# A change to a kernel

A Trainium2 kernel in Tile. Each change is traced through the code before it is run; then its result is given, and at the end why.

## The inputs

From the reference program:

~~~python
D_MODEL = 2048
BATCH = 1
SEQ = 256
DEPTH = 2
CHUNK = 64
N_A = DEPTH // 2
N_B = DEPTH - N_A
GDN_HEADS = 16
GDN_DK = 128
GDN_DV = 128
GDN_CONV = 4
GDN_QK_DIM = GDN_HEADS * GDN_DK
GDN_V_DIM = GDN_HEADS * GDN_DV
GDN_IN_DIM = 2 * GDN_QK_DIM + 2 * GDN_V_DIM + 2 * GDN_HEADS
DIFF_HEADS = 8
DIFF_DH = 128
DIFF_QK_DIM = DIFF_HEADS * 2 * DIFF_DH
DIFF_V_DIM = DIFF_HEADS * 2 * DIFF_DH
Q_BLOCK = 128
D_FF = 5632
FFN_CONV = 3
EPS = 1e-6
kernel_name = 'yoco_gdn_diffattn_convffn_trunk'
_drawn_inputs = setup_inputs
def setup_inputs(seed: int = 0) -> dict:
    key = jax.random.key(seed)
    ks = jax.random.split(key, 24)
    f32 = jnp.float32
    def dense(k, shape, fan_in):
        return jax.random.normal(k, shape, f32) * (fan_in ** -0.5)
    def gain(k, shape):
        return 1.0 + 0.02 * jax.random.normal(k, shape, f32)
    dt = jnp.exp(jax.random.uniform(ks[9], (N_A, GDN_HEADS), f32, math.log(1e-3), math.log(1e-1)))
    return {
        'x': jax.random.normal(ks[0], (BATCH, SEQ, D_MODEL), f32),
        'norm_mix_pre': gain(ks[1], (DEPTH, D_MODEL)),
        'norm_mix_post': gain(ks[2], (DEPTH, D_MODEL)),
        'norm_ffn_pre': gain(ks[3], (DEPTH, D_MODEL)),
        'norm_ffn_post': gain(ks[4], (DEPTH, D_MODEL)),
        'gdn_w_in': dense(ks[5], (N_A, D_MODEL, GDN_IN_DIM), D_MODEL),
        'gdn_conv_w': dense(ks[6], (N_A, GDN_CONV, 2 * GDN_QK_DIM + GDN_V_DIM), GDN_CONV),
        'gdn_a_log': jnp.log(jax.random.uniform(ks[7], (N_A, GDN_HEADS), f32, 1.0, 16.0)),
        'gdn_dt_bias': dt + jnp.log(-jnp.expm1(-dt)),
        'gdn_norm_w': gain(ks[8], (N_A, GDN_DV)),
        'gdn_w_out': dense(ks[10], (N_A, GDN_V_DIM, D_MODEL), GDN_V_DIM),
        'kv_norm_w': gain(ks[11], (D_MODEL,)),
        'w_kv': dense(ks[12], (D_MODEL, DIFF_QK_DIM + DIFF_V_DIM), D_MODEL),
        'diff_w_q': dense(ks[13], (N_B, D_MODEL, DIFF_QK_DIM), D_MODEL),
        'diff_lq1': 0.1 * jax.random.normal(ks[14], (N_B, DIFF_DH), f32),
        'diff_lk1': 0.1 * jax.random.normal(ks[15], (N_B, DIFF_DH), f32),
        'diff_lq2': 0.1 * jax.random.normal(ks[16], (N_B, DIFF_DH), f32),
        'diff_lk2': 0.1 * jax.random.normal(ks[17], (N_B, DIFF_DH), f32),
        'diff_subln_w': gain(ks[18], (N_B, 2 * DIFF_DH)),
        'diff_w_o': dense(ks[19], (N_B, DIFF_V_DIM, D_MODEL), DIFF_V_DIM),
        'ffn_w_up': dense(ks[20], (DEPTH, D_MODEL, 2 * D_FF), D_MODEL),
        'ffn_conv_w': dense(ks[21], (DEPTH, FFN_CONV, D_FF), FFN_CONV),
        'ffn_conv_b': 0.01 * jax.random.normal(ks[22], (DEPTH, D_FF), f32),
        'ffn_w_down': dense(ks[23], (DEPTH, D_FF, D_MODEL), D_FF),
    }
def setup_inputs(seed=0):
    import zlib
    import numpy as np
    out = dict(_drawn_inputs(seed))
    spreads = {}
    factors = {'norm_ffn_post': 3.147,
     'kv_norm_w': 13.01,
     'diff_subln_w': 41.512,
     'ffn_conv_b': 6.321,
     'diff_lq1': 2.889,
     'diff_lk1': 2.897}
    for name, (base, spread) in spreads.items():
        noise = np.random.default_rng([zlib.crc32(name.encode()), seed]).standard_normal(out[name].shape)
        drawn = base * np.exp(spread * noise) if base else spread * noise
        out[name] = __import__('jax').numpy.asarray(drawn.astype(out[name].dtype))
    for name, factor in factors.items():
        out[name] = (out[name] * factor).astype(out[name].dtype)
    return out
~~~

## The kernel

This version passes the check below. Parts that the changes do not touch are left out, as marked.

~~~python
import math
import numpy as np
import concourse.bass as bass
import concourse.tile as tile
from concourse import mybir
F32 = mybir.dt.float32
BF16 = mybir.dt.bfloat16
F32R = mybir.dt.float32r
AF = mybir.ActivationFunctionType
ALU = mybir.AluOpType
AX = mybir.AxisListType
P = 128
D = 2048
S = 256
KD = D // P
NH = 16
DFF = 5632
NF = DFF // P
AH = 8
EPS = 1e-6
RAW, HI, LO = 4, 4, 4
LAG = 1
AHEAD = 5
FLIP = 3
WARM = 8
# ... lines 26 to 33 stand in the diff
DRAM = bass.MemoryType.DRAM
def trunk(tc, a, out):
    nc = tc.nc
    with (
        tc.tile_pool(name="const", bufs=1) as cst,
        tc.tile_pool(name="stream", bufs=1) as stp,
        tc.tile_pool(name="big", bufs=15) as bigp,
# ... lines 41 to 43 left out
        tc.tile_pool(name="ax", bufs=4, space=PSUM) as axp,
# ... lines 45 to 47 left out
class Lazy:
    def __init__(self, trunk, name):
        self.trunk, self.name, self.tiles = trunk, name, {}
# ... lines 51 to 54 left out
class Blocks:
    def __init__(self, w, at):
        self.w, self.at = w, at
    def __getitem__(self, i):
        nb, kg = i
        c, k = self.at + 4 * nb, kg * 2 % 8
        return self.w[c:c + 4, kg // 4, :, k * P:(k + 2) * P].rearrange("c p w -> p c w")
class Split:
    def __init__(self, trunk, nk, name):
        self.trunk, self.name, self.nk, self.tiles = trunk, name, nk, {}
    def both(self, k):
        i = k // 4
        if i not in self.tiles:
            self.tiles[i] = self.trunk.q(f"{self.name}_{i}", F32R)
        b = (k % 4) * 512
        return self.tiles[i][:, b:b + 512]
    def hi(self, k):
        return self.both(k)[:, 0:256]
    def lo(self, k):
        return self.both(k)[:, 256:512]
# ... lines 75 to 86 stand in the diff
        return [self.q(f"{name}_{i}", dtype) for i in range(n)]
    def split(self, nk, name):
        return Split(self, nk, name)
    def ax(self, name):
        return self.axp.tile([P, 512], F32, tag="ax", name=name)
    def mm(self, name):
        return self.mmp.tile([P, 512], F32, tag="mm", name=name)
    def t(self, shape, name, tag, bufs=2, dtype=F32):
        return self.tmp.tile(shape, dtype, tag=tag, name=name, bufs=bufs)
    def constants(self):
        nc, cst, a = self.nc, self.cst, self.a
        self.ident = cst.tile([P, P], F32, name="ident")
# ... lines 99 to 139 left out
        self.subw = cst.tile([P, 2], F32, name="subw")
        nc.vector.tensor_scalar(self.subw, self.c["gates"][:, 2:4], 1.0 - LAMBDA_INIT, None, op0=ALU.mult)
    def rsqrt(self, dst, src, scale):
        nc = self.nc
        n = dst.free_size()
        nc.gpsimd.tensor_scalar(dst, src, scale, EPS, op0=ALU.mult, op1=ALU.add)
        nc.gpsimd.tensor_tensor(dst, dst, self.nhalf[:, :n], op=ALU.pow)
    def after_halves(self, n, fn):
        self.due.append([n, fn])
    def raw(self, src, name):
        raw = self.stp.tile([P, 1024], F32, tag="raw", bufs=RAW, name=f"raw_{name}")
# ... lines 151 to 153 left out
    def half(self, src, name, apart=False):
# ... lines 155 to 159 left out
        self.due = [d for d in self.due if d[0] >= 0]
        cut = 2 if self.ahead else 1
        raw = self.ahead.pop(0) if self.ahead else self.raw(src, name)
        if apart:
            x = self.q(f"held_{name}", F32R)
            hi, lo = x[:, 0:1024], x[:, 1024:2048]
        else:
            hi = self.stp.tile([P, 1024], F32R, tag="hi", bufs=HI, name=f"hi_{name}")
            lo = self.stp.tile([P, 1024], F32R, tag="lo", bufs=LO, name=f"lo_{name}")
# ... lines 169 to 173 left out
    def wstat(self, srcs, xT, name, early=0):
        nc = self.nc
        ps = [self.mm(f"ps_{name}_{i}") for i in range(len(srcs))]
        for hf in range(2):
            parts = [self.half(src[hf], f"{name}_{i}_{hf}") for i, src in enumerate(srcs)]
            ks = range(hf * 8, hf * 8 + 8)
            todo = [(k, tt) for tt in range(2) for k in ks if k < early] + [(k, None) for k in ks if k >= early]
            for k, tt in todo:
                w = slice(k % 8 * P, (k % 8 + 1) * P)
                for o, (hi, lo) in zip(ps, parts):
                    x, to = xT.both(k), o
                    if tt is not None:
                        x, to = (y.rearrange("p (a t) -> p a t", a=2)[:, :, tt * P:(tt + 1) * P] for y in (x, to))
                        lx, lt = x[:, 0, :], to[:, 1, :]
                    else:
# ... lines 189 to 201 stand in the diff
    def add_halves(self, dst, ps, name, rows=slice(0, P), scaled=True):
        nc = self.nc
        c = self.t([P, S], f"c_{name}", "c256")
        nc.scalar.copy(c[rows], ps[rows, 256:512])
        nc.vector.tensor_tensor(dst, ps[rows, 0:256], c[rows], op=ALU.add)
        if scaled:
            nc.vector.tensor_tensor(dst, dst, self.rb[rows], op=ALU.mult)
    def xstat(self, src, nk, xT, evac, name, ahead=0):
        for nb in range(4):
            ps = [self.mm(f"ps_{name}_{nb}_{tt}") for tt in range(2)]
            n = nk // 2
            late = ahead if nb == 3 else 0
# ... lines 214 to 233 left out
        for nb in range(4):
# ... lines 235 to 243 left out
    def xstat_piece(self, ps, xT, tt, held, nk, blocks=False):
        nc = self.nc
        for kg, (hi, lo) in held:
            for kk in range(2):
# ... lines 248 to 253 left out
                xh, xl = xT.lhs(k, tt)
# ... lines 255 to 257 left out
    def square(self, tt, q):
        junk = self.t([P, 512], "jk", "junk", dtype=BF16)
# ... lines 260 to 265 stand in the diff
    def pair(self, name):
        return [self.ax(f"{name}_{i}") for i in range(2)]
    def enter_first(self):
        wi, xT, name, keep = self.entry
# ... lines 270 to 285 left out
    def enter(self):
        nc = self.nc
        wi, xT, name, keep = self.entry
# ... lines 289 to 291 left out
            def first(i):
                if i < 4 and i * 4 >= split:
                    quads[i] = self.pair(f"tr_{name}_{i}")
                    for j in range(4):
                        self.flip(quads[i][j % 2], j // 2 * S, i * 4 + j, 0)
# ... lines 297 to 337 left out
        for tt in range(2):
# ... lines 339 to 341 left out
        self.rb = self.t([P, S], f"rb_{name}", "rb", bufs=1)
        nc.vector.tensor_copy(self.rb, pb[:, 0:256])
    def put(self, xT, k, src, wi, tt=None):
        nc = self.nc
        w = self.c["cols"][:, wi, k:k + 1]
        hi, lo = xT.hi(k), xT.lo(k)
        if tt is not None:
            hi, lo = (x[:, tt * P:(tt + 1) * P] for x in (hi, lo))
        nc.scalar.activation(hi, src, AF.Copy, scale=w)
        nc.vector.scalar_tensor_tensor(lo, src, w, hi.bitcast(F32), op0=ALU.mult, op1=ALU.subtract)
# ... lines 352 to 354 left out
        self.after_halves(WP_AFTER, lambda wp=self.wp: self.nc.sync.dma_start(wp, self.a["post"][which:which + 1, :].partition_broadcast(P)))
# ... lines 356 to 358 left out
        junk = self.t([P, 512], f"jp_{nb}_{tt}", "junk", dtype=BF16)
        nc.scalar.activation(junk, ps, AF.Square, accum_out=self.ssp[:, tt, nb:nb + 1])
# ... lines 361 to 378 left out
    def gdn(self):
# ... lines 380 to 383 left out
        xT = self.split(KD, "xT_in")
        first = [a["w_in"][64], a["w_in"][16], a["w_in"][17]]
        def load(q):
            sl = slice(q * 512, (q + 1) * 512)
# ... lines 388 to 390 left out
        for _ in range(WARM):
            nc.tensor.matmul(warm[:, 0:P], self.ones, self.ones, start=True, stop=True)
        self.ahead = [self.raw(None, f"first{i}") for i in range(3)]
# ... lines 394 to 403 left out
        gate, *ks = self.wstat(first, xT, "in")
        ma1 = self.qs(4, "ma1")
        ma2 = self.qs(2, "ma2")
        szt = self.qs(2, "sz")
# ... lines 408 to 450 stand in the diff
        units = self.q("units")
        pt = self.ax("cT_ps")
        nc.tensor.transpose(pt[0:32, 0:P], cc.rearrange("p a h -> p (a h)"), self.ident)
        cT = self.t([32, P], "cT", "jq")
        nc.vector.tensor_copy(cT, pt[0:32, 0:P])
        fl = lambda x: x.rearrange("p a h -> p (a h)")
        for p in range(2):
# ... lines 458 to 501 stand in the diff
    def key_products(self, h, K, MA1, MA2, g):
        nc = self.nc
        k, m1, m2 = K[h], MA1[h], MA2[h]
        pp = self.ax(f"kk_{h}")
        nc.tensor.matmul(pp[:, 0:S], k[:, 0:P], k, start=True, stop=True)
        nc.tensor.matmul(pp[:, S:384], k[:, P:S], k[:, P:S], start=True, stop=True)
        for p, at in ((0, 0), (1, S)):
            junk = self.t([P, P], f"jd{h}", "jd")
# ... lines 510 to 529 stand in the diff
        self.add_halves(s, ps, f"qkv{ct}")
        w = self.c["gconv"]
        y = self.t([P, S], f"y{ct}", "y256")
        nc.scalar.activation(y, s, AF.Copy, scale=w[:, ct, 3:4])
        for j in (1, 2, 3):
            nc.vector.scalar_tensor_tensor(y[:, j:S], s[:, 0:S - j], w[:, ct, 3 - j:4 - j], y[:, j:S], op0=ALU.mult, op1=ALU.add)
        nc.scalar.activation(dst, y, AF.Silu)
    def gates_and_decays(self, ps, ma1, ma2, szt):
# ... lines 538 to 540 left out
        after, upto = szt[0][:, 1024:1152], szt[0][:, 1152:1280]
# ... lines 542 to 549 left out
        w1, w2, ee, z = (szt[0][:, i * S:(i + 1) * S] for i in range(4))
        bg = self.t([P, S], "ba_bg", "y256")
        nc.gpsimd.memset(bg, 0.0)
        B = slice(0, 16)
        nc.scalar.activation(bg[B], s[B], AF.Exp, scale=-1.0)
        nc.vector.tensor_scalar(bg[B], bg[B], 1.0, None, op0=ALU.add)
# ... lines 556 to 562 stand in the diff
        nc.vector.tensor_tensor(w1[A], w1[A], xa[A], op=ALU.min)
        nc.scalar.activation(ee[A], w1[A], AF.Exp)
        nc.scalar.activation(nA[A], g[A, 1:2], AF.Exp)
        nc.vector.tensor_scalar(w1[A], ee[A], 1.0, None, op0=ALU.add)
        nc.scalar.activation(w2[A], w1[A], AF.Ln)
        nc.vector.tensor_scalar(w1[A], w1[A], -1.0, None, op0=ALU.add)
        nc.vector.tensor_scalar(z[A], w1[A], 0.0, None, op0=ALU.is_equal)
        nc.vector.tensor_tensor(w1[A], w1[A], z[A], op=ALU.add)
        nc.vector.tensor_tensor(w2[A], w2[A], z[A], op=ALU.add)
        nc.vector.reciprocal(w1[A], w1[A])
        nc.vector.tensor_tensor(w2[A], w2[A], w1[A], op=ALU.mult)
# ... lines 574 to 586 stand in the diff
                o = (q % 2) * 1024 + p * 512
                m = szt[1][:, o:o + 512].rearrange("p (h i) -> p h i", h=4)
                nc.vector.tensor_tensor(
                    m, upto.unsqueeze(1).to_broadcast([P, 4, P]),
                    bgT[:, p, 32 + q * 4:36 + q * 4].unsqueeze(2).to_broadcast([P, 4, P]), op=ALU.mult)
                gm.append(m)
# ... lines 593 to 600 left out
            m1 = ma1[q].rearrange("p (h a i) -> p h a i", h=4, a=2)[:, :, 1, :]
            m2 = ma2[q // 2].rearrange("p (h a i) -> p h a i", h=8, a=2)[:, (q % 2) * 4:(q % 2) * 4 + 4, 1, :]
            nc.scalar.activation(m1[:, :, 0:P], v(d1), AF.Exp)
            nc.scalar.activation(m2, v(d2), AF.Exp)
            for j in range(4):
                h = q * 4 + j
# ... lines 607 to 613 stand in the diff
            m = ms[grp * 4 // n].rearrange("p (h a i) -> p h a i", h=n, a=2)
            h0 = grp * 4 % n
            for b in range(4):
                bs = slice(b * 32, (b + 1) * 32)
                u = (p * 4 + b) * NH + grp * 4
                self.nc.gpsimd.dma_start(self.um[u:u + 4].rearrange("h j i -> j h i"), m[bs, h0:h0 + 4, 0, bs])
    def eliminate(self, cT, T128, room):
        nc, um, uc, ut, un = self.nc, self.um, self.uc, self.ut, self.un
# ... lines 622 to 630 left out
        nc.gpsimd.tensor_tensor(m, m, cu.unsqueeze(1).to_broadcast([P, 32, 32]), op=ALU.mult)
        for k in range(31):
            n, w = 31 - k, k + 1
            pr = self.t([P, n, w], f"pr{k}", "junk")
            nc.gpsimd.tensor_tensor(
                pr, m[:, k, k + 1:32].unsqueeze(2).to_broadcast([P, n, w]),
                tu[:, k, 0:w].unsqueeze(1).to_broadcast([P, n, w]), op=ALU.mult)
            nc.gpsimd.tensor_tensor(tu[:, k + 1:32, 0:w], tu[:, k + 1:32, 0:w], pr, op=ALU.subtract)
# ... lines 639 to 743 stand in the diff
        self.enter()
        w = self.c["fconv"]
        hT = self.split(NF, f"hT{l}")
        tiles = self.wstats(a[f"w_up{l}"], xT, SIDE, f"up{l}")
        for f in range(NF):
            s = self.t([P, S], f"gs{l}_{f}", "s256")
            self.add_halves(s, next(tiles), f"g{l}_{f}")
            y = self.t([P, S], f"gy{l}_{f}", "y256")
            nc.vector.tensor_scalar(y, s, w[:, l, f, 2:3], w[:, l, f, 3:4], op0=ALU.mult, op1=ALU.add)
# ... lines 753 to 759 stand in the diff
            nc.vector.tensor_tensor(hT.lo(f), u, hT.hi(f).bitcast(F32), op=ALU.subtract)
        self.begin_post(1 + 2 * l, f"f{l}")
        if l == 0:
            self.entry = (2, self.split(KD, "xT_q"), "at", Lazy(self, "hT_kv"))
        self.xstat(a[f"w_dn{l}"], NF, hT, self.evac_post, f"d{l}", ahead=AHEAD)
    def attention(self):
# ... lines 766 to 769 left out
        kq = [kqt[c // 4][:, (c % 4) * 512:(c % 4 + 1) * 512].rearrange("p (a t) -> p a t", a=2) for c in range(2 * AH)]
        for c, ps in enumerate(self.wstats(a["w_q"], xq, SIDE, "aq")):
            self.add_halves(kq[c][:, 1, :], ps, f"aq{c}")
        xkv = self.split(KD, "xT_kv")
        for k in range(KD):
# ... lines 775 to 792 stand in the diff
        self.xstat(a["w_o"], KD, oT, self.evac_post, "ao", ahead=AHEAD)
    def weights_of(self, h, kq, aT):
# ... lines 795 to 805 stand in the diff
            mx = self.t([P, 2], f"mx{c}", "mx2")
            pr = self.t([P, 384], f"pr{c}", "xx", bufs=3)
            for i, sl in enumerate(parts):
                nc.vector.tensor_reduce(mx[:, i:i + 1], s[:, sl], axis=AX.X, op=ALU.max, negate=True)
            for i, sl in enumerate(parts):
                nc.scalar.activation(pr[:, sl], s[:, sl], AF.Exp, bias=mx[:, i:i + 1], accum_out=rs[:, m, i:i + 1])
# ... lines 812 to 853 stand in the diff
        self.h = self.resp.tile([P, 2, D], F32, name="h")
        self.gdn()
        self.ffn(0)
        self.attention()
        self.last = True
        self.ffn(1)
        for tt in range(2):
            for q in range(4):
                if tt == 1:
                    self.update(1, q * 512, 512)
                sl = slice(q * 512, (q + 1) * 512)
# ... lines 865 to 873 left out
def _layout(i):
    f = np.float32
    w_in = np.zeros((D, 65 * P), f)
# ... lines 877 to 879 left out
    cols = np.zeros((P, 6, KD), f)
# ... lines 881 to 930 left out
~~~

## The check

Each version is built for the chip and then run in the instruction-level simulator with its race detector on. The run must end, and the outputs must be finite and agree with the reference within bounds. A version can fail by a data race, a semaphore race, a deadlock, NaN or inf, wrong values, a read of memory that it has not written, or a refusal by the build. The simulator fills memory that was never written with NaN and refuses most reads of bytes that still belong to an earlier tile. Tile gives a tile its slot at its first write; tiles of one tag take their slots in the order in which the code first writes them, while other ready work may be reordered; a deadlock over slots is found when the kernel is built.

## Change 1, to the kernel above

~~~diff
--- before.py
+++ after.py
@@ -26,8 +26,7 @@
 EARLY = 8
 SIDE = 2
 WP_AFTER = 7
-KEY_LAG, MERGE_AT, HOME_AT = 8, 11, 8
-SMALL = 4
+BACK_AT, HOME_AT = 11, 8
 NEG = -1.0e30
 LAMBDA_INIT = 0.8 - 0.6 * math.exp(-0.3)
 PSUM = bass.MemoryType.PSUM
@@ -75,12 +74,67 @@
     def lhs(self, k, tt):
         x = self.both(k)
         return x[:, tt * P:(tt + 1) * P], x[:, 256 + tt * P:256 + (tt + 1) * P]
+class Heads:
+    DEPTH = 6
+    def __init__(self, trunk, MA1, MA2, T128, negc, rb, rq, SZ, oT, room):
+        self.k, self.nc = trunk, trunk.nc
+        self.MA1, self.MA2, self.T128, self.negc, self.rb, self.rq = MA1, MA2, T128, negc, rb, rq
+        self.SZ, self.oT, self.room = SZ, oT, room
+        self.under_way = [None] * self.DEPTH
+    def step(self, new):
+        self.under_way = [{"h": new[0], "vT": new[1]} if new else None] + self.under_way[:-1]
+        at = [x for x in enumerate(self.under_way) if x[1]]
+        if not at:
+            return
+        ps = [self.k.ax(f"px{at[0][1]['h']}_{i}") for i in range(3)]
+        room = [ps[0][:, 0:256], ps[0][:, 256:384], ps[0][:, 384:512], ps[1][:, 256:384], ps[1][:, 0:256], ps[2][:, 0:256]]
+        for i, x in reversed(at):
+            (self.turn, self.first, self.across, self.second, self.outputs, self.finish)[i](x, room[i])
+    def turn(self, x, c):
+        nc, h = self.nc, x["h"]
+        x["vs"], x["x"] = self.room[h % 4], self.room[4 + h % 4]
+        for p in range(2):
+            nc.tensor.transpose(c[:, p * P:(p + 1) * P], x["vT"][:, p * P:(p + 1) * P], self.k.ident)
+        for p in range(2):
+            nc.vector.tensor_scalar(x["vs"][:, p, :], c[:, p * P:(p + 1) * P], self.rb[:, p, h:h + 1], None, op0=ALU.mult)
+    def first(self, x, c):
+        self.nc.tensor.matmul(c, self.T128[0][:, x["h"], :], x["vs"][:, 0, :], start=True, stop=True)
+        self.nc.scalar.copy(x["x"][:, 0, :], c)
+    def across(self, x, c):
+        h, v = x["h"], x["vs"][:, 1, :]
+        self.nc.tensor.matmul(c, self.MA1[h][:, 0, P:S], x["x"][:, 0, :], start=True, stop=True)
+        self.nc.vector.scalar_tensor_tensor(v, c, self.negc[:, 1, h:h + 1], v, op0=ALU.mult, op1=ALU.add)
+    def second(self, x, c):
+        self.nc.tensor.matmul(c, self.T128[1][:, x["h"], :], x["vs"][:, 1, :], start=True, stop=True)
+        self.nc.scalar.copy(x["x"][:, 1, :], c)
+    def outputs(self, x, c):
+        nc, k, h = self.nc, self.k, x["h"]
+        po = [c[:, p * P:(p + 1) * P] for p in range(2)]
+        nc.tensor.matmul(po[0], self.MA1[h][:, 1, 0:P], x["x"][:, 0, :], start=True, stop=True)
+        nc.tensor.matmul(po[1], self.MA1[h][:, 1, P:S], x["x"][:, 0, :], start=True, stop=False)
+        nc.tensor.matmul(po[1], self.MA2[h][:, 1, :], x["x"][:, 1, :], start=False, stop=True)
+        ss = k.t([P, 2], f"os{h}", "os2", bufs=4)
+        ro = k.t([P, 2], f"or{h}", "or2", bufs=4)
+        on = x["on"] = k.t([P, 2, P], f"on{h}", "on")
+        for p in range(2):
+            nc.scalar.activation(on[:, p, :], po[p], AF.Square, scale=self.rq[:, p, h:h + 1], accum_out=ss[:, p:p + 1])
+        k.rsqrt(ro, ss, 1.0 / P)
+        nc.gpsimd.tensor_tensor(ro, ro, self.rq[:, :, h], op=ALU.mult)
+        for p in range(2):
+            nc.vector.scalar_tensor_tensor(on[:, p, :], po[p], ro[:, p:p + 1], self.SZ[h][p], op0=ALU.mult, op1=ALU.mult)
+    def finish(self, x, c):
+        nc, h, w = self.nc, x["h"], self.k.c["cols"][:, 4, 0:1]
+        for p in range(2):
+            nc.tensor.transpose(c[:, p * P:(p + 1) * P], x["on"][:, p, :], self.k.ident)
+        hi, lo = self.oT.hi(h), self.oT.lo(h)
+        nc.scalar.activation(hi, c, AF.Copy, scale=w)
+        nc.vector.scalar_tensor_tensor(lo, c, w, hi.bitcast(F32), op0=ALU.mult, op1=ALU.subtract)
 class Trunk:
     def __init__(self, nc, tc, a, out, cst, stp, bigp, resp, tmp, mmp, axp, scr):
         self.nc, self.tc, self.a, self.out = nc, tc, a, out
         self.cst, self.stp, self.bigp, self.resp, self.tmp = cst, stp, bigp, resp, tmp
         self.mmp, self.axp, self.scr = mmp, axp, scr
-        self.due, self.ahead, self.side = [], [], []
+        self.due, self.ahead = [], []
     def q(self, name, dtype=F32):
         return self.bigp.tile([P, 2048], dtype, tag="R", name=name)
     def qs(self, n, name, dtype=F32):
@@ -189,13 +243,9 @@
                         lx, lt = xT.hi(k), o[:, 256:512]
                     nc.tensor.matmul(to, hi[:, w], x, start=(k == 0 and tt != 1), stop=False)
                     nc.tensor.matmul(lt, lo[:, w], lx, start=False, stop=(k == KD - 1))
-                self.beside()
         return ps
-    def beside(self):
-        if self.side:
-            self.side.pop(0)()
-    def wstats(self, srcs, xT, first, name):
-        for o in self.wstat([srcs[i] for i in range(first)], xT, f"{name}_f", EARLY):
+    def wstats(self, srcs, xT, first, name, early=EARLY):
+        for o in self.wstat([srcs[i] for i in range(first)], xT, f"{name}_f", early):
             yield o
         for i in range(first, srcs.shape[0]):
             yield self.wstat([srcs[i]], xT, f"{name}_{i}")[0]
@@ -260,6 +310,8 @@
         self.nc.scalar.activation(junk, self.h[:, tt, q * 512:(q + 1) * 512], AF.Square, accum_out=self.ssh[:, tt, q:q + 1])
     def flip(self, ps, at, k, tt):
         self.nc.tensor.transpose(ps[:, at:at + P], self.h[:, tt, k * P:(k + 1) * P], self.ident)
+    def pe_in_order(self):
+        return self.tc.manual_schedule(engines={mybir.EngineType.PE})
     def in_order(self):
         E = mybir.EngineType
         return self.tc.manual_schedule(engines={E.PE, E.DVE, E.Activation})
@@ -408,43 +460,42 @@
         MA1 = [ma1[h // 4].rearrange("p (h a i) -> p h a i", h=4, a=2)[:, h % 4] for h in range(NH)]
         MA2 = [ma2[h // 8].rearrange("p (h a i) -> p h a i", h=8, a=2)[:, h % 8] for h in range(NH)]
         SZ = [[szt[tt][:, h * P:(h + 1) * P] for tt in range(2)] for h in range(NH)]
-        beta = self.gates_and_decays(gate, ma1, ma2, szt)
+        with self.pe_in_order():
+            self.gdn_heads(gate, ks, xT, ma1, ma2, szt, MA1, MA2, SZ)
+    def gdn_heads(self, gate, ks, xT, ma1, ma2, szt, MA1, MA2, SZ):
+        nc, a = self.nc, self.a
+        bg, decays = self.gates_and_decays(gate, ma1, ma2, szt)
         g = {n: self.cst.tile([P, 2, NH], F32, name=n) for n in ("ssk", "ssq", "cc", "negc", "rbt", "rq")}
         dram = lambda n, shape: self.scr.tile(shape, F32, name=n)
         self.um, self.uc = dram("um_d", [P, 32, 32]), dram("uc_d", [P, 32])
         self.ut, self.un = dram("ut_d", [P, 32, 32]), dram("un_d", [P, 32, 32])
         K = [self.h[:, h // 8, (h % 8) * S:(h % 8 + 1) * S] for h in range(NH)]
-        late = []
-        def lagging(lag, most, fn, *args):
-            late.append((fn, args))
-            for _ in range(most):
-                if len(late) > lag:
-                    f, x = late.pop(0)
-                    f(*x)
-        def drain():
-            while late:
-                f, x = late.pop(0)
-                f(*x)
-        def key_products(h):
-            self.key_products(h, K, MA1, MA2, g)
-            if h % 4 == 3:
-                self.units_out(h // 4, ma1, ma2)
+        def key_group(*heads):
+            for h in heads:
+                self.key_products(h, K, MA1, MA2, g)
+                if h % 4 == 3:
+                    self.units_out(h // 4, ma1, ma2)
         r = self.r
         def evac_z(nb, tt, ps):
             nc.scalar.activation(szt[tt][:, nb * 512:(nb + 1) * 512], ps, AF.Silu, scale=r[:, tt:tt + 1])
         z = self.xstat_steps(Blocks(a["w_in"], 48), KD, xT, evac_z, "z")
+        groups = {(7, 0): bg, (8, 0): lambda: decays(0), (8, 1): lambda: decays(1), (9, 0): lambda: decays(2), (9, 1): lambda: decays(3)}
+        for i, hs in enumerate(((0, 1, 2), (3, 4, 5), (6, 7, 8), (9, 10, 11), (12, 13))):
+            groups[10 + i, 1] = lambda hs=hs: key_group(*hs)
         for h in range(NH):
             if h >= len(ks):
                 ks.append(self.wstat([a["w_in"][16 + h]], xT, f"k{h}")[0])
             self.conv_silu(K[h], ks[h], 16 + h)
-            lagging(max(1, min(KEY_LAG, 2 * (NH - 1 - h))), 3, key_products, h)
+            groups.get((h, 0), lambda: None)()
             if h >= NH // 2:
                 next(z)
-        drain()
+            groups.get((h, 1), lambda: None)()
+        q0 = self.wstat([a["w_in"][0]], xT, "q0")[0]
+        key_group(14, 15)
         cc, negc, rb, rq = g["cc"], g["negc"], g["rbt"], g["rq"]
         nc.vector.tensor_scalar(cc, g["ssk"], EPS, None, op0=ALU.add)
         nc.vector.reciprocal(cc, cc)
-        nc.vector.tensor_tensor(cc, cc, beta, op=ALU.mult)
+        nc.vector.tensor_tensor(cc, cc, bg.beta, op=ALU.mult)
         nc.vector.tensor_scalar(negc, cc, -1.0, None, op0=ALU.mult)
         t128 = self.qs(2, "t128")
         T128 = [t.rearrange("p (h i) -> p h i", h=NH) for t in t128]
@@ -458,44 +509,52 @@
             nc.gpsimd.dma_start(
                 self.uc[p * 64:(p + 1) * 64].rearrange("(b h) i -> h b i", b=4),
                 cT[p * NH:(p + 1) * NH].rearrange("h (b i) -> h b i", b=4))
-        self.eliminate(cT, T128, units)
+        back = self.eliminate(cT, T128, units)
         self.rsqrt(fl(rb), fl(g["ssk"]), 1.0)
-        nc.gpsimd.tensor_tensor(rb, rb, beta, op=ALU.mult)
+        nc.gpsimd.tensor_tensor(rb, rb, bg.beta, op=ALU.mult)
+        merge = self.merge(ma1, ma2, cc, T128, units)
+        late = []
         for h in range(NH):
-            if h == MERGE_AT:
-                self.merge(ma1, ma2, cc, T128, units)
-            ps = self.wstat([a["w_in"][h]], xT, f"q{h}")[0]
-            qT = self.t([P, S], f"qT{h}", "vT", bufs=3)
+            if h == BACK_AT:
+                back[0]()
+                self.after_halves(2, back[1])
+            ps = self.wstat([a["w_in"][h]], xT, f"q{h}")[0] if h > 0 else q0
+            qT = self.t([P, S], f"qT{h}", "vT", bufs=4)
             self.conv_silu(qT, ps, h)
-            lagging(LAG, 1, self.query_products, h, qT, K, MA1, MA2, g)
-            for _ in range(2 - h % 2):
+            next(z)
+            if len(late) == 2:
+                self.query_products(late, K, MA1, MA2, g)
+                late = []
+            late.append((h, qT))
+            if h > BACK_AT + 1:
+                next(merge)
+            if h % 2 == 0:
                 next(z)
         for _ in z:
             pass
         oT = self.split(KD, "oT_gdn")
-        vs, heads = [], []
+        room = [self.h[:, 1, i * S:(i + 1) * S].rearrange("p (a d) -> p a d", a=2) for i in range(8)]
+        pipe = Heads(self, MA1, MA2, T128, negc, rb, rq, SZ, oT, room)
         for h in range(NH):
             ps = self.wstat([a["w_in"][32 + h]], xT, f"v{h}")[0]
+            vT = self.t([P, S], f"vT{h}", "vT", bufs=4)
+            self.conv_silu(vT, ps, 32 + h)
             if h == 0:
-                drain()
+                for _ in merge:
+                    pass
+                self.query_products(late, K, MA1, MA2, g)
                 self.rsqrt(fl(rq), fl(g["ssq"]), 1.0)
                 nc.gpsimd.tensor_scalar(rq, rq, P ** -0.5, None, op0=ALU.mult)
-                assert not self.side
-            vT = self.t([P, S], f"vT{h}", "vT", bufs=3)
-            self.conv_silu(vT, ps, 32 + h)
-            vs.append((h, vT))
-            if len(vs) > 1:
-                heads.append(self.head(*vs.pop(0), MA1, MA2, T128, negc, rb, rq))
-            if len(heads) > 1:
-                self.head_end(*heads.pop(0), SZ, oT)
+            else:
+                pipe.step(last)
+            last = (h, vT)
             if h == HOME_AT:
-                for tt in range(2):
-                    for q in range(4):
-                        self.after_halves(tt * 8 + q * 2, lambda tt=tt, sl=slice(q * 512, (q + 1) * 512): nc.sync.dma_start(
-                            self.h[:, tt, sl], a["x"][tt * P:(tt + 1) * P, sl]))
-        heads.append(self.head(*vs.pop(0), MA1, MA2, T128, negc, rb, rq))
-        for i, x in enumerate(heads):
-            self.after_halves(1 + 2 * i, lambda x=x: self.head_end(*x, SZ, oT))
+                for q in range(4):
+                    self.after_halves(q * 2, lambda sl=slice(q * 512, (q + 1) * 512): nc.sync.dma_start(self.h[:, 0, sl], a["x"][0:P, sl]))
+        for q in range(4):
+            self.after_halves(10 + q * 2, lambda sl=slice(q * 512, (q + 1) * 512): nc.sync.dma_start(self.h[:, 1, sl], a["x"][P:S, sl]))
+        for i in range(pipe.DEPTH):
+            self.after_halves(1 + i, lambda x=last if i == 0 else None: pipe.step(x))
         self.begin_post(0, "gdn")
         self.entry = (1, self.split(KD, "xT_f0"), "f0", None)
         self.xstat(a["w_out"], KD, oT, self.evac_post, "wo", ahead=AHEAD)
@@ -510,20 +569,24 @@
             nc.vector.scalar_tensor_tensor(junk, pp[:, at:at + P], 1.0, self.ident, op0=ALU.mult, op1=ALU.mult, accum_out=g["ssk"][:, p, h:h + 1])
         nc.vector.tensor_tensor(m1[:, 0, :], pp[:, 0:S], m1[:, 1, :], op=ALU.mult)
         nc.vector.tensor_tensor(m2[:, 0, :], pp[:, S:384], m2[:, 1, :], op=ALU.mult)
-    def query_products(self, h, q, K, MA1, MA2, g):
-        nc = self.nc
-        k, m1, m2 = K[h], MA1[h], MA2[h]
-        pp = self.ax(f"kq_{h}")
-        nc.tensor.matmul(pp[:, 0:S], k[:, 0:P], q, start=True, stop=True)
-        nc.tensor.matmul(pp[:, S:384], k[:, P:S], q[:, P:S], start=True, stop=True)
-        pq = self.ax(f"qt_{h}")
-        for p in range(2):
-            qt = pq[:, p * P:(p + 1) * P]
-            nc.tensor.transpose(qt, q[:, p * P:(p + 1) * P], self.ident)
-            junk = self.t([P, P], f"jq{h}{p}", "jq")
-            nc.scalar.activation(junk, qt, AF.Square, accum_out=g["ssq"][:, p, h:h + 1])
-        nc.vector.tensor_tensor(m1[:, 1, :], pp[:, 0:S], m1[:, 1, :], op=ALU.mult)
-        nc.vector.tensor_tensor(m2[:, 1, :], pp[:, S:384], m2[:, 1, :], op=ALU.mult)
+    def query_products(self, heads, K, MA1, MA2, g):
+        nc = self.nc
+        pq = self.ax(f"qt_{heads[0][0]}")
+        pps = []
+        for i, (h, q) in enumerate(heads):
+            k, pp = K[h], self.ax(f"kq_{h}")
+            nc.tensor.matmul(pp[:, 0:S], k[:, 0:P], q, start=True, stop=True)
+            nc.tensor.matmul(pp[:, S:384], k[:, P:S], q[:, P:S], start=True, stop=True)
+            for p in range(2):
+                nc.tensor.transpose(pq[:, i * S + p * P:i * S + (p + 1) * P], q[:, p * P:(p + 1) * P], self.ident)
+            pps.append(pp)
+        for i, ((h, q), pp) in enumerate(zip(heads, pps)):
+            m1, m2 = MA1[h], MA2[h]
+            nc.vector.tensor_tensor(m1[:, 1, :], pp[:, 0:S], m1[:, 1, :], op=ALU.mult)
+            nc.vector.tensor_tensor(m2[:, 1, :], pp[:, S:384], m2[:, 1, :], op=ALU.mult)
+            for p in range(2):
+                junk = self.t([P, P], f"jq{h}{p}", "jq")
+                nc.scalar.activation(junk, pq[:, i * S + p * P:i * S + (p + 1) * P], AF.Square, accum_out=g["ssq"][:, p, h:h + 1])
     def conv_silu(self, dst, ps, ct):
         nc = self.nc
         s = self.t([P, S], f"s{ct}", "s256")
@@ -556,7 +619,7 @@
         nc.vector.reciprocal(bg[B], bg[B])
         A = slice(32, 48)
         g = self.c["gates"]
-        xa = self.t([P, S], "ba_xa", "vT", bufs=3)
+        xa = self.t([P, S], "ba_xa", "vT", bufs=4)
         nA = self.t([P, 1], "ba_nA", "sm1", bufs=4)
         nc.vector.tensor_scalar(xa[A], s[A], g[A, 0:1], None, op0=ALU.add)
         nc.vector.tensor_scalar(w1[A], xa[A], -1.0, None, op0=ALU.mult)
@@ -574,13 +637,15 @@
         nc.vector.tensor_tensor(w2[A], w2[A], ee[A], op=ALU.mult)
         nc.vector.scalar_tensor_tensor(w2[A], xa[A], 0.0, w2[A], op0=ALU.max, op1=ALU.add)
         nc.vector.tensor_scalar(bg[A], w2[A], nA[A], -1.0, op0=ALU.mult, op1=ALU.mult)
-        pt = self.ax("bgT_ps")
-        for p in range(2):
-            nc.tensor.transpose(pt[:, p * 64:(p + 1) * 64], bg[0:64, p * P:(p + 1) * P], self.ident[0:64, 0:64])
         bgT = self.cst.tile([P, 2, 64], F32, name="bgT")
-        nc.vector.tensor_copy(bgT, pt[:, 0:128].rearrange("p (a c) -> p a c", a=2))
+        def turn():
+            pt = self.ax("bgT_ps")
+            for p in range(2):
+                nc.tensor.transpose(pt[:, p * 64:(p + 1) * 64], bg[0:64, p * P:(p + 1) * P], self.ident[0:64, 0:64])
+            nc.vector.tensor_copy(bgT, pt[:, 0:128].rearrange("p (a c) -> p a c", a=2))
+        turn.beta = bgT[:, :, 0:NH]
         sfx = self.t([P, NH], "sfx", "sfx", bufs=1)
-        for q in range(4):
+        def decays(q):
             hs = slice(q * 4, (q + 1) * 4)
             gm = []
             for p in range(2):
@@ -607,7 +672,7 @@
                 nc.scalar.activation(m1[:, j, P:S], d3[:, j * P:(j + 1) * P], AF.Exp, bias=sfx[:, h:h + 1])
             for m in (m1[:, :, 0:P], m2):
                 nc.gpsimd.affine_select(out=m, in_=m, compare_op=ALU.is_ge, fill=0.0, base=0, pattern=[[0, 4], [1, P]], channel_multiplier=-1)
-        return bgT[:, :, 0:NH]
+        return turn, decays
     def units_out(self, grp, ma1, ma2):
         for p, ms in ((0, ma1), (1, ma2)):
             n = NH // len(ms)
@@ -639,105 +704,66 @@
         nc.gpsimd.tensor_copy(m, tu.rearrange("p i c -> p c i"))
         nc.gpsimd.dma_start(ut, m)
         nc.gpsimd.dma_start(un, tu)
-        for p in range(2):
+        def back(p):
             for b in range(4):
                 u = slice((p * 4 + b) * NH, (p * 4 + b + 1) * NH)
                 bs = slice(b * 32, (b + 1) * 32)
-                nc.gpsimd.dma_start(T128[p][bs, :, bs], ut[u].rearrange("h c i -> c h i"))
+                nc.sync.dma_start(T128[p][bs, :, bs], ut[u].rearrange("h c i -> c h i"))
                 if b < 3:
                     o = (b * 32 + 64) % 128
-                    nc.gpsimd.dma_start(T128[p][bs, :, o:o + 32], un[u].rearrange("h i c -> i h c"))
+                    nc.sync.dma_start(T128[p][bs, :, o:o + 32], un[u].rearrange("h i c -> i h c"))
+        return lambda: back(0), lambda: back(1)
     def merge(self, ma1, ma2, cc, T128, room):
         nc = self.nc
         def mt(p, h):
             ms = (ma1, ma2)[p]
             n = NH // len(ms)
             return ms[h // n].rearrange("p (h a i) -> p h a i", h=n, a=2)[:, h % n, 0, :]
-        todo = self.side
-        def small(fns):
-            for i in range(0, len(fns), SMALL):
-                todo.append(lambda part=fns[i:i + SMALL]: [f() for f in part])
         def prod(o, x, y):
-            return lambda: nc.tensor.matmul(o(), x(), y(), start=True, stop=True)
-        def quarters(p):
+            nc.tensor.matmul(o, x, y, start=True, stop=True)
+        A, B = (slice(0, 32), slice(64, 96)), (slice(32, 64), slice(96, 128))
+        quarters = []
+        for p in range(2):
             t = T128[p]
-            box = {}
-            def begin():
-                box[1] = self.ax(f"iw{p}").rearrange("p (h i) -> p h i", h=NH)
-                box[2] = self.ax(f"ix{p}").rearrange("p (h i) -> p h i", h=NH)
-            todo.append(begin)
+            w1 = self.ax(f"iw{p}").rearrange("p (h i) -> p h i", h=NH)
+            for h in range(NH):
+                for a, b, o in ((A[0], B[0], 64), (A[1], B[1], 0)):
+                    prod(w1[b, h, :], mt(p, h)[a, b], t[a, h, o:o + 32])
             ws = room[:, p * 512:(p + 1) * 512].rearrange("p (h i) -> p h i", h=NH)
-            A, B = (slice(0, 32), slice(64, 96)), (slice(32, 64), slice(96, 128))
-            small([
-                prod(lambda b=b, h=h: box[1][b, h, :], lambda a=a, b=b, h=h: mt(p, h)[a, b], lambda a=a, h=h, o=o: t[a, h, o:o + 32])
-                for h in range(NH) for a, b, o in ((A[0], B[0], 64), (A[1], B[1], 0))])
-            def scaled():
-                for b in B:
-                    nc.vector.tensor_tensor(ws[b], box[1][b], cc[b, p, :].unsqueeze(2).to_broadcast([32, NH, 32]), op=ALU.mult)
-            todo.append(scaled)
-            small([
-                prod(lambda a=a, h=h: box[2][a, h, :], lambda b=b, h=h: ws[b, h, :], lambda b=b, h=h: t[b, h, b])
-                for h in range(NH) for a, b in zip(A, B)] + [
-                prod(lambda h=h: box[2][B[0], h, :], lambda h=h: t[B[0], h, B[0]], lambda h=h: ws[B[0], h, :]) for h in range(NH)])
-            def placed():
+            for b in B:
+                nc.vector.tensor_tensor(ws[b], w1[b], cc[b, p, :].unsqueeze(2).to_broadcast([32, NH, 32]), op=ALU.mult)
+            quarters.append(ws)
+        yield
+        for p, ws in enumerate(quarters):
+            t = T128[p]
+            w2 = self.ax(f"ix{p}").rearrange("p (h i) -> p h i", h=NH)
+            for h in range(NH):
                 for a, b in zip(A, B):
-                    nc.vector.tensor_scalar(t[a, :, b], box[2][a], -1.0, None, op0=ALU.mult)
-                nc.vector.tensor_scalar(t[B[0], :, 64:96], box[2][B[0]], -1.0, None, op0=ALU.mult)
-                nc.gpsimd.memset(t[A[1], :, 0:32], 0.0)
-            todo.append(placed)
-        def halves(p, i):
-            t = T128[p]
-            a, b, hs, box = slice(0, 64), slice(64, 128), slice(i * 8, (i + 1) * 8), {}
-            def begin():
-                box[0] = self.ax(f"iy{p}{i}").rearrange("p (h i) -> p h i", h=8)
-            todo.append(begin)
-            ws = room[:, 1024 + i * 512:1536 + i * 512].rearrange("p (h i) -> p h i", h=8)
-            small([prod(lambda h=h: box[0][b, h, :], lambda h=h: mt(p, i * 8 + h)[a, b], lambda h=h: t[a, i * 8 + h, b]) for h in range(8)])
-            todo.append(lambda: nc.vector.tensor_tensor(ws[b], box[0][b], cc[b, p, hs].unsqueeze(2).to_broadcast([64, 8, 64]), op=ALU.mult))
-            small([prod(lambda h=h: box[0][a, h, :], lambda h=h: ws[b, h, :], lambda h=h: t[b, i * 8 + h, b]) for h in range(8)])
-            todo.append(lambda: nc.vector.tensor_scalar(t[a, hs, b], box[0][a], -1.0, None, op0=ALU.mult))
-        quarters(0)
-        quarters(1)
+                    prod(w2[a, h, :], ws[b, h, :], t[b, h, b])
+            for h in range(NH):
+                prod(w2[B[0], h, :], t[B[0], h, B[0]], ws[B[0], h, :])
+            for a, b in zip(A, B):
+                nc.vector.tensor_scalar(t[a, :, b], w2[a], -1.0, None, op0=ALU.mult)
+            nc.vector.tensor_scalar(t[B[0], :, 64:96], w2[B[0]], -1.0, None, op0=ALU.mult)
+            nc.gpsimd.memset(t[A[1], :, 0:32], 0.0)
+        yield
+        a, b = slice(0, 64), slice(64, 128)
+        halves = []
         for p in range(2):
             for i in range(2):
-                halves(p, i)
-    def head(self, h, vT, MA1, MA2, T128, negc, rb, rq):
-        nc = self.nc
-        px = self.ax(f"px{h}")
-        c = [px[:, i * P:(i + 1) * P] for i in range(4)]
-        vs = self.t([P, 2, P], f"vs{h}", "vs")
-        x = self.t([P, 2, P], f"x{h}", "xx", bufs=3)
-        for p in range(2):
-            nc.tensor.transpose(c[p], vT[:, p * P:(p + 1) * P], self.ident)
-        for p in range(2):
-            nc.vector.tensor_scalar(vs[:, p, :], c[p], rb[:, p, h:h + 1], None, op0=ALU.mult)
-        nc.tensor.matmul(c[2], T128[0][:, h, :], vs[:, 0, :], start=True, stop=True)
-        nc.scalar.copy(x[:, 0, :], c[2])
-        nc.tensor.matmul(c[3], MA1[h][:, 0, P:S], x[:, 0, :], start=True, stop=True)
-        nc.vector.scalar_tensor_tensor(vs[:, 1, :], c[3], negc[:, 1, h:h + 1], vs[:, 1, :], op0=ALU.mult, op1=ALU.add)
-        nc.tensor.matmul(c[2], T128[1][:, h, :], vs[:, 1, :], start=True, stop=True)
-        nc.scalar.copy(x[:, 1, :], c[2])
-        po = px[:, 0:S].rearrange("p (a d) -> p a d", a=2)
-        nc.tensor.matmul(po[:, 0, :], MA1[h][:, 1, 0:P], x[:, 0, :], start=True, stop=True)
-        nc.tensor.matmul(po[:, 1, :], MA1[h][:, 1, P:S], x[:, 0, :], start=True, stop=False)
-        nc.tensor.matmul(po[:, 1, :], MA2[h][:, 1, :], x[:, 1, :], start=False, stop=True)
-        ss = self.t([P, 2], f"os{h}", "os2", bufs=4)
-        ro = self.t([P, 2], f"or{h}", "or2", bufs=4)
-        on = self.t([P, 2, P], f"on{h}", "on")
-        for p in range(2):
-            nc.scalar.activation(on[:, p, :], po[:, p, :], AF.Square, scale=rq[:, p, h:h + 1], accum_out=ss[:, p:p + 1])
-        self.rsqrt(ro, ss, 1.0 / P)
-        nc.gpsimd.tensor_tensor(ro, ro, rq[:, :, h], op=ALU.mult)
-        return h, px, po, on, ro
-    def head_end(self, h, px, po, on, ro, SZ, oT):
-        nc = self.nc
-        for p in range(2):
-            nc.vector.scalar_tensor_tensor(on[:, p, :], po[:, p, :], ro[:, p:p + 1], SZ[h][p], op0=ALU.mult, op1=ALU.mult)
-        for p in range(2):
-            nc.tensor.transpose(px[:, 256 + p * P:256 + (p + 1) * P], on[:, p, :], self.ident)
-        w = self.c["cols"][:, 4, 0:1]
-        nc.scalar.activation(oT.hi(h), px[:, 256:512], AF.Copy, scale=w)
-        nc.vector.scalar_tensor_tensor(oT.lo(h), px[:, 256:512], w, oT.hi(h).bitcast(F32), op0=ALU.mult, op1=ALU.subtract)
+                t, hs, at = T128[p], slice(i * 8, (i + 1) * 8), (2 * p + i) * 512
+                w = self.ax(f"iy{p}{i}").rearrange("p (h i) -> p h i", h=8)
+                for h in range(8):
+                    prod(w[b, h, :], mt(p, i * 8 + h)[a, b], t[a, i * 8 + h, b])
+                ws = room[:, at:at + 512].rearrange("p (h i) -> p h i", h=8)
+                nc.vector.tensor_tensor(ws[b], w[b], cc[b, p, hs].unsqueeze(2).to_broadcast([64, 8, 64]), op=ALU.mult)
+                halves.append((t, hs, ws, w, i))
+        yield
+        for t, hs, ws, w, i in halves:
+            for h in range(8):
+                prod(w[a, h, :], ws[b, h, :], t[b, i * 8 + h, b])
+            nc.vector.tensor_scalar(t[a, hs, b], w[a], -1.0, None, op0=ALU.mult)
+        yield
     def ffn(self, l):
         nc, a = self.nc, self.a
         xT = self.entry[1]
@@ -753,7 +779,7 @@
             for j in (1, 2):
                 nc.vector.scalar_tensor_tensor(y[:, j:S], s[:, 0:S - j], w[:, l, f, 2 - j:3 - j], y[:, j:S], op0=ALU.mult, op1=ALU.add)
             nc.scalar.activation(y, y, AF.Silu)
-            u = self.t([P, S], f"u{l}_{f}", "vT", bufs=3)
+            u = self.t([P, S], f"u{l}_{f}", "vT", bufs=4)
             self.add_halves(u, next(tiles), f"u{l}_{f}")
             nc.vector.tensor_tensor(u, u, y, op=ALU.mult)
             nc.scalar.copy(hT.hi(f), u)
@@ -775,18 +801,30 @@
             self.put(xkv, k, hT[k // 8][:, (k % 8) * S:(k % 8 + 1) * S], 5)
         at = self.qs(2, "aT")
         aT = [at[h // 4][:, (h % 4) * 384:(h % 4 + 1) * 384] for h in range(AH)]
-        for c, ps in enumerate(self.wstats(a["w_k"], xkv, 1, "ak")):
+        with self.pe_in_order():
+            self.attend_all(kq, xkv, aT)
+    def attend_all(self, kq, xkv, aT):
+        nc, a = self.nc, self.a
+        turn = lambda: None
+        for c, ps in enumerate(self.wstats(a["w_k"], xkv, 1, "ak", 0)):
             self.add_halves(kq[c][:, 0, :], ps, f"ak{c}")
-            if c % 2 == 1:
-                self.after_halves(2, lambda h=c // 2: self.weights_of(h, kq, aT[h]))
+            if c % 2 == 0 and c > 0:
+                turn()
+                turn = self.weights_of(c // 2 - 1, kq, aT[c // 2 - 1])
         vt = self.qs(2, "va")
         oT = self.split(KD, "oT_at")
         r = self.r
+        def last_weights():
+            turn()
+            ends.append(self.weights_of(AH - 1, kq, aT[AH - 1]))
         def evac_v(nb, tt, ps):
             nc.vector.tensor_scalar(vt[tt][:, nb * 512:(nb + 1) * 512], ps, r[:, tt:tt + 1], None, op0=ALU.mult)
             if tt == 1:
-                for h in (2 * nb, 2 * nb + 1):
-                    self.attend(h, vt, aT[h], oT)
+                self.after_halves(2, lambda hs=(2 * nb, 2 * nb + 1): ends.append(self.attend(hs, vt, aT, oT)))
+                self.after_halves(4, lambda: ends.pop(0)())
+        ends = []
+        self.after_halves(1, last_weights)
+        self.after_halves(4, lambda: ends.pop(0)())
         self.xstat(a["w_v"], KD, xkv, evac_v, "av")
         self.begin_post(2, "at")
         self.entry = (3, self.split(KD, "xT_f1"), "f1", None)
@@ -795,11 +833,14 @@
         nc = self.nc
         parts = (slice(0, P), slice(P, 384))
         pm, rs = [], self.t([P, 2, 2], f"rs{h}", "rs4")
-        for m in range(2):
-            c = 2 * h + m
+        scores = []
+        for c in (2 * h, 2 * h + 1):
             ps = self.ax(f"sc{c}")
             nc.tensor.matmul(ps[:, 0:P], kq[c][:, 1, 0:P], kq[c][:, 0, 0:P], start=True, stop=True)
             nc.tensor.matmul(ps[:, P:384], kq[c][:, 1, P:S], kq[c][:, 0, :], start=True, stop=True)
+            scores.append(ps)
+        for m, ps in enumerate(scores):
+            c = 2 * h + m
             s = self.t([P, 384], f"sm{c}", "vs")
             for sl, mask in ((parts[0], self.amask[:, P:S]), (parts[1], self.amask)):
                 nc.vector.scalar_tensor_tensor(s[:, sl], ps[:, sl], P ** -0.5, mask, op0=ALU.mult, op1=ALU.add)
@@ -812,42 +853,52 @@
             pm.append(pr)
         nc.vector.reciprocal(rs, rs)
         nc.vector.tensor_scalar(rs[:, 1, :], rs[:, 1, :], self.lam, None, op0=ALU.mult)
-        pt = self.ax(f"at{h}")
         for i, sl in enumerate(parts):
             nc.vector.tensor_scalar(pm[1][:, sl], pm[1][:, sl], rs[:, 1, i:i + 1], None, op0=ALU.mult)
             nc.vector.scalar_tensor_tensor(pm[0][:, sl], pm[0][:, sl], rs[:, 0, i:i + 1], pm[1][:, sl], op0=ALU.mult, op1=ALU.subtract)
-        for j in range(3):
-            nc.tensor.transpose(pt[:, j * P:(j + 1) * P], pm[0][:, j * P:(j + 1) * P], self.ident)
-        nc.scalar.copy(aT, pt[:, 0:384])
-    def attend(self, h, vt, aT, oT):
-        nc = self.nc
-        es = slice(h * 256, (h + 1) * 256)
-        po = self.ax(f"po{h}").rearrange("p (t e) -> p t e", t=2)
-        nc.tensor.matmul(po[:, 0, :], aT[:, 0:P], vt[0][:, es], start=True, stop=True)
-        nc.tensor.matmul(po[:, 1, :], aT[:, P:S], vt[0][:, es], start=True, stop=False)
-        nc.tensor.matmul(po[:, 1, :], aT[:, S:384], vt[1][:, es], start=False, stop=True)
-        ss = self.t([P, 2], f"as{h}", "os2", bufs=4)
-        ro = self.t([P, 2], f"ar{h}", "or2", bufs=4)
-        on = self.t([P, 2, 256], f"aon{h}", "on")
-        for tt in range(2):
-            nc.scalar.activation(on[:, tt, :], po[:, tt, :], AF.Square, accum_out=ss[:, tt:tt + 1])
-        self.rsqrt(ro, ss, 1.0 / 256)
-        self.after_halves(3, lambda: self.attend_end(h, po, on, ro, oT))
-    def attend_end(self, h, po, on, ro, oT):
-        nc = self.nc
-        for tt in range(2):
-            nc.vector.tensor_scalar(on[:, tt, :], po[:, tt, :], ro[:, tt:tt + 1], None, op0=ALU.mult)
-        pt = self.ax(f"aot{h}")
-        for e in range(2):
+        def turn():
+            pt = self.ax(f"at{h}")
+            for j in range(3):
+                nc.tensor.transpose(pt[:, j * P:(j + 1) * P], pm[0][:, j * P:(j + 1) * P], self.ident)
+            nc.scalar.copy(aT, pt[:, 0:384])
+        return turn
+    def attend(self, hs, vt, aT, oT):
+        nc = self.nc
+        outs = []
+        for h in hs:
+            es = slice(h * 256, (h + 1) * 256)
+            po = self.ax(f"po{h}").rearrange("p (t e) -> p t e", t=2)
+            nc.tensor.matmul(po[:, 0, :], aT[h][:, 0:P], vt[0][:, es], start=True, stop=True)
+            nc.tensor.matmul(po[:, 1, :], aT[h][:, P:S], vt[0][:, es], start=True, stop=False)
+            nc.tensor.matmul(po[:, 1, :], aT[h][:, S:384], vt[1][:, es], start=False, stop=True)
+            outs.append(po)
+        ons = []
+        for h, po in zip(hs, outs):
+            ss = self.t([P, 2], f"as{h}", "os2", bufs=4)
+            ro = self.t([P, 2], f"ar{h}", "or2", bufs=4)
+            on = self.t([P, 2, 256], f"aon{h}", "on")
             for tt in range(2):
-                b = e * 256 + tt * P
-                nc.tensor.transpose(pt[:, b:b + P], on[:, tt, e * P:(e + 1) * P], self.ident)
-        for e in range(2):
-            k = 2 * h + e
-            w = self.subw[:, e:e + 1]
-            hi, lo = oT.hi(k), oT.lo(k)
-            nc.scalar.activation(hi, pt[:, e * 256:(e + 1) * 256], AF.Copy, scale=w)
-            nc.vector.scalar_tensor_tensor(lo, pt[:, e * 256:(e + 1) * 256], w, hi.bitcast(F32), op0=ALU.mult, op1=ALU.subtract)
+                nc.scalar.activation(on[:, tt, :], po[:, tt, :], AF.Square, accum_out=ss[:, tt:tt + 1])
+            self.rsqrt(ro, ss, 1.0 / 256)
+            for tt in range(2):
+                nc.vector.tensor_scalar(on[:, tt, :], po[:, tt, :], ro[:, tt:tt + 1], None, op0=ALU.mult)
+            ons.append(on)
+        def end():
+            pts = []
+            for h, on in zip(hs, ons):
+                pt = self.ax(f"aot{h}")
+                for e in range(2):
+                    for tt in range(2):
+                        b = e * 256 + tt * P
+                        nc.tensor.transpose(pt[:, b:b + P], on[:, tt, e * P:(e + 1) * P], self.ident)
+                pts.append(pt)
+            for h, pt in zip(hs, pts):
+                for e in range(2):
+                    k, w = 2 * h + e, self.subw[:, e:e + 1]
+                    hi, lo = oT.hi(k), oT.lo(k)
+                    nc.scalar.activation(hi, pt[:, e * 256:(e + 1) * 256], AF.Copy, scale=w)
+                    nc.vector.scalar_tensor_tensor(lo, pt[:, e * 256:(e + 1) * 256], w, hi.bitcast(F32), op0=ALU.mult, op1=ALU.subtract)
+        return end
     def run(self):
         nc = self.nc
         self.last = False
~~~

### Trace

1. Hunks in order.
- Constants: `KEY_LAG`, `MERGE_AT` and `SMALL` go, `BACK_AT = 11` comes.
- New class `Heads`: six stages, three `ax` banks a step, `vs` and `x` in slices of `self.h[:, 1]`, tags `os2`, `or2`, `on`.
- `side` and `beside` go; `wstats` gains `early`; `pe_in_order` fixes PE order.
- `gdn` is split. The `bg` transpose and decays become closures; key products come in groups, queries in pairs; `merge` becomes a generator; the second half of x, in `h[:,1]`, is reloaded later.
- Tag `vT` grows from 3 to 4 slots.
- The T128 return moves from the gpsimd to the sync queue, in two parts.
- Attention: transposes and ends are deferred, under fixed PE order.

2. Are `bg` and `bgT` live until used? `bg` has tag `y256`, default 2 slots. It is filled early and read by `turn` only at (7,0). Meanwhile `conv_silu` asks for y16 up to y23. One slot stays with `bg`; y16 takes the other, and y17 follows when the Silu of y16 ends. A slot is given at first write from those free, so a chain on one slot moves. Its accessors are ACT and DVE and wait on no later PE work, so `k7` completes and `turn` runs. `turn.beta` is a view of `bgT`, first read in `cc`, after (7,0). Closed.

3. Can z output overwrite the decay scratch? `decays` reads `szt[0][:,1024:1280]` and writes `szt[1]`; the last call is (9,1). `next(z)` first comes at h=8. The calls total 8 in the key loop, then 16+8 in the query loop: 32, which matches four `nb` of eight halves (nk // 2 = 8). At (9,1) two steps have run. The body of `xstat_steps` is left out, but the count puts the first evacuation at about h=15. Closed on that count.

4. Key groups: (10,1) takes heads 0–2, and (14,1) takes 12 and 13. K[13] exists at h=14, and all four decay quarters exist after (9,1). Heads 14 and 15 follow the loop. `units_out` fires at 3, 7, 11, 15, after its fourth head each time. All 16 columns of `ssk` and all units are written before `cc` and `eliminate`.

5. T128 return. `back[0]` is issued at h=11. `after_halves(2, back[1])` fires on the third following half: two in `q11`, one in z. Hence both precede `next(merge)` at h=13. `ut` and `un` are written by gpsimd DMAs and read by sync DMAs. The Trainium skill page "DMA: Bandwidth & Descriptors" says a dependent DMA must wait for the first one's completion semaphore; these are pool tiles in DRAM with visible accesses, so Tile supplies that wait. SBUF partitions are in dim 0, no cast occurs, and sync is legal. Could stalled weight loads behind them block `eliminate`? Its inputs (units, cT) come from earlier PE work only. No cycle.

6. `merge` over the four `ax` banks. h=13: iw0, iw1, read by DVE and freed. h=14: pair (12,13) takes three banks first, then ix0, ix1. h=15: iy00, iy01, iy10, iy11, all four held until the fourth part, since that part writes `w[a]`. Does anything ask for an `ax` bank in between? The rest of z and `v0` use `mm`; `late` holds 14 and 15 but is not issued. `for _ in merge` then frees all four, and only after it comes `query_products`. No circular wait. The room slices `at = (2 * p + i) * 512` end at 2048 exactly. Quarter `ws` was consumed in part two. The quadrant arithmetic equals the removed one; the memset of rows 64:96, columns 0:32 still follows the read with o=0.

7. `start=True` in shared banks. The skill page "PSUM — Partial Sum Buffer" says `first_mm` clears bits for the whole bank on the written quadrants but leaves data. In ps[1], `outputs` finishes po[0], starts po[1] and adds MA2 immediately; `second` writes columns 256:384 only afterwards, because `reversed(at)` runs stage 4 before 3. No open group is cut. ps[0] gets only complete products and transposes, and so do the merge banks.

8. `Heads` storage. Head h entering at step s writes `vs` slot h%4 at s and reads it last at s+3; h+4 writes at s+4. `x` slot 4+h%4 is written from s+1 and read at s+4; h+4 writes it at s+5. Middle trip, head 8 entering: head 4 is in stage 4 and reads x slot 4, while head 7 in stage 1 uses x slot 7: disjoint. `on` lives from s+4 to s+5, with `finish` before the next `outputs`: two slots suffice. Does the room hit K[8..15], also in `h[:,1]`? The final `query_products` precedes the first `pipe.step`, so Tile orders those reads first.

9. Banks per step: three of four, first written in order ps[2], ps[1], ps[0]. Each is released by ACT or DVE work that needs at most gpsimd rsqrt on SBUF, never later PE work. Early steps never write ps[2]; an unwritten tile takes no slot. Repeated names `px15_0` in the drain resemble the repeated `jk` name.

10. Drain. After the v loop head 14 sits in stage 0 and 9 has finished. Drain step i finishes head 10+i, fired at 0-based half i+1. `w_out` first needs head 10 at half 5 and head 15 at half 7; the steps fire at 1 and 6. The x reload of `h[:,1]` starts at half 10, after the last room use. `h[:,0]` reload starts at v8, after all query products.

11. `vT` with 4 slots: two late queries plus the current tile make three. Growth is 1 KiB; the space total cannot be formed because the constants are left out.

12. Attention. At c=2 head 0 has kq[0], kq[1]; at c=14 head 6. `last_weights` turns head 6 and starts 7; its turn pops four halves into w_v. Tag `xx` has 3 slots: pm[0] of one head and two of the next after its turn. `attend` takes two `po` and `end` two more. The final pair's `end` fires at half 4 of `w_o`, before k=12..15 at halves 6 and 7. `on` is freed before the next pair. With `early` 0 the k=0 product starts the whole bank, so accumulation is sound.

13. Names: `self.side` is gone from all printed users. Whether left-out lines nest `in_order` inside `pe_in_order` is not visible.

14. The riskiest access is the four-bank hold in part three of `merge` under fixed PE order; `for _ in merge` ahead of `query_products` closes it. Next is the long-lived `bg` in a two-slot tag, closed by allocation from free slots. No fault was found; the forecast is a pass, with doubt from unseen nesting and space.

Verdict before the run: it passes the check (chance of passing: 77 in 100).

### Result

The version passed the check. It also gave the right result on a Trainium2 chip.

## Why change 1 passed

A near version deadlocked:

~~~text
DeadlockException: Deadlock detected!
Tile kq_14_3564 (needed by I-3565, InstMatmult from kernel.py::578) is waiting for a slot of tag 'ax' of pool 'ax' (bufs=4); all of that tag's slots are held by iy00_3466, iy01_3476, iy10_3486, iy11_3496.
Tile hi_v3_0_0_3758 (needed by I-3760, InstTensorCopy from kernel.py::225) is waiting for a slot of tag 'hi' of pool 'stream' (bufs=4); all of that tag's slots are held by hi_v1_0_0_3628, hi_v1_0_1_3650, hi_v2_0_0_3692, hi_v2_0_1_3714.
[cut]
~~~

From that version to this one:

~~~diff
--- before.py
+++ after.py
@@ -541,7 +541,7 @@
             self.conv_silu(vT, ps, 32 + h)
             if h == 0:
-                self.query_products(late, K, MA1, MA2, g)
                 for _ in merge:
                     pass
+                self.query_products(late, K, MA1, MA2, g)
                 self.rsqrt(fl(rq), fl(g["ssq"]), 1.0)
                 nc.gpsimd.tensor_scalar(rq, rq, P ** -0.5, None, op0=ALU.mult)
~~~

The change could most easily have broken at the third part of `merge`. At h=15 it claims four `ax` tiles, iy00, iy01, iy10 and iy11. Each is needed again by the fourth part, `prod(w[a, h, :], ws[b, h, :], t[b, i * 8 + h, b])`, so none can be released before that part has run. The near version's message gives `bufs=4` and lists exactly those four as holders.

The near version called `self.query_products(late, K, MA1, MA2, g)` ahead of `for _ in merge`. Its first `ax` write is the matmul into kq_14, which needs a fifth slot. The holders are released only after the fourth part's DVE reads of `w[a]`, which wait for matmuls that come later in the code, and `with self.pe_in_order()` around `gdn_heads` keeps PE from taking them first. That closes the cycle. The line about hi_v3_0_0 waiting on tag `hi` is likely a consequence: the v1 and v2 weight tiles cannot be consumed behind the stuck matmul.

In this version `for _ in merge` stands first, so the fourth part's matmuls come before those into kq_14 and qt_14, and its DVE reads can release the four tiles. The deciding rule, slots given at first write and held until the last use, comes from the stated check and the message; the order comes from the code.

The trace in hindsight. The forecast was right. Step 6 decided it: four `ax` tiles held across the yield, the fourth part run before the last query pair. Step 14 named that as the riskiest access, which the near version's message confirms. One detail of step 10 is off: the reload of `h[:,0]` is queued at the end of trip h=8, after the halves of v8, so by the step's own counting its first DMA is issued at the first half of v9. That is still after all query products, so the step's conclusion holds.

Steps 3, 5, 10 and 12 rest partly on left-out bodies of `xstat_steps`, `half` and `xstat`, for when a z step evacuates and when an `after_halves` entry fires. Step 6 also relies on z taking no `ax` tile. The pass settles the doubts of steps 11 and 13 over space and nesting; the build accepted both. It also shows that the long-lived `bg` of step 2 blocks nothing here.

To carry over. When work is split into parts under a fixed PE order, count the PSUM slots held across each split and, where they are all of the tag's `bufs`, check that nothing issued before the releasing part first-writes another tile of that tag.
